# A change to a kernel

A Trainium2 kernel in Tile. Each change is traced through the code before it is run; then its result is given, and at the end why.

## The inputs

From the reference program:

~~~python
D_MODEL = 1024
BATCH = 1
SEQ = 256
DEPTH = 2
GRID_W = 64
CTX_LEN = 256
RWKV_HEAD = 64
RWKV_WIDTH = D_MODEL
RWKV_HEADS = RWKV_WIDTH // RWKV_HEAD
LORA_W = 64
LORA_A = 64
LORA_G = 160
GN_EPS = RWKV_HEAD * 1e-5
CONV_CH = D_MODEL
CONV_K = 31
PEER_HEADS = 8
PEER_NKEYS = 128
PEER_EXPERTS = PEER_NKEYS * PEER_NKEYS
PEER_QDIM = 256
PEER_HALF = PEER_QDIM // 2
PEER_TOPK = 16
PEER_CHUNK = 256
N_BRANCH = 2
NORM_EPS = 1e-6
LN_EPS = 1e-5
P_RWKV = 3 * RWKV_WIDTH + 2 * LORA_W + 2 * LORA_A + LORA_G
P_CONV = 2 * CONV_CH
P_GATE = N_BRANCH * D_MODEL
P_IN = P_RWKV + P_CONV + P_GATE
RWKV_SPLITS = (RWKV_WIDTH, 2 * RWKV_WIDTH, 3 * RWKV_WIDTH,
               3 * RWKV_WIDTH + LORA_W, 3 * RWKV_WIDTH + 2 * LORA_W,
               3 * RWKV_WIDTH + 2 * LORA_W + LORA_A, 3 * RWKV_WIDTH + 2 * LORA_W + 2 * LORA_A)
kernel_name = 'hybrid_rwkv7_conformer_peer_flow_block'
~~~

The reference program's inputs, by name, type and shape:

~~~text
x: float32 [1, 256, 1024]
c: float32 [1, 1024]
ctx: float32 [1, 256, 1024]
c_ctx: float32 [1024]
ada_w: float32 [2, 1024, 6144]
ada_b: float32 [2, 6144]
norm1_g: float32 [2, 1024]
norm2_g: float32 [2, 1024]
w_in: float32 [2, 1024, 7584]
shift_mu: float32 [2, 2, 3488]
w0: float32 [2, 2, 1024]
w2: float32 [2, 2, 64, 1024]
a0: float32 [2, 2, 1024]
a2: float32 [2, 2, 64, 1024]
g2: float32 [2, 160, 1024]
k_k: float32 [2, 1024]
k_a: float32 [2, 1024]
r_k: float32 [2, 16, 64]
lnx_g: float32 [2, 1024]
lnx_b: float32 [2, 1024]
w_oA: float32 [2, 1024, 1024]
conv_w: float32 [2, 31, 1024]
cnorm_g: float32 [2, 1024]
cnorm_b: float32 [2, 1024]
w_oB: float32 [2, 1024, 1024]
gate_b: float32 [2, 2048]
w_out: float32 [2, 1024, 1024]
w_q: float32 [2, 1024, 2048]
sub_keys: float32 [2, 8, 2, 128, 128]
peer_u: float32 [2, 16384, 1024]
peer_v: float32 [2, 16384, 1024]
final_g: float32 [1024]
~~~

## The kernel

This version passes the check below. Parts that the changes do not touch are left out, as marked.

~~~python
from contextlib import ExitStack
import numpy as np
import concourse.bass as bass
import concourse.tile as tile
from concourse import mybir
from concourse._compat import with_exitstack
F32 = mybir.dt.float32
FR = mybir.dt.float32r
U32 = mybir.dt.uint32
I32 = mybir.dt.int32
AF = mybir.ActivationFunctionType
OP = mybir.AluOpType
AX = mybir.AxisListType
PSUM = bass.MemoryType.PSUM
DRAM = bass.MemoryType.DRAM
P = 128
D = 1024
KT = 8
SEQ = 256
HEAD = 64
CH = 64
NKEY = 128
NH = 8
TOPK = 16
# ... lines 25 to 44 left out
def constants():
    c = np.zeros((P, NCST), np.float32)
    def put(name, a):
        o, n = CST[name]
        c[: a.shape[0], o:o + n] = a.reshape(a.shape[0], n)
    put("ident", np.eye(P, dtype=np.float32))
# ... lines 51 to 58 left out
    put("maskq", ((a < b) & (a // 16 == b // 16)).astype(np.float32))
    put("maskb", (a // 16 == np.arange(2)[None]).astype(np.float32))
    put("iota", np.tile(np.arange(P, dtype=np.float32), (P, 1)))
    put("rst", np.tile((np.arange(256) % CH != 0).astype(np.float32), (P, 1)))
    return c
# ... lines 64 to 71 stand in the diff
def body(ctx: ExitStack, tc: tile.TileContext, I, out):
    nc = tc.nc
    pe, act, dve, pool, sp = nc.tensor, nc.scalar, nc.vector, nc.gpsimd, nc.sync
    mm = pe.matmul
    const = ctx.enter_context(tc.tile_pool(name="const", bufs=1))
    wst = ctx.enter_context(tc.tile_pool(name="wst", bufs=2))
    dram = ctx.enter_context(tc.tile_pool(name="dram", bufs=1, space=DRAM))
# ... lines 79 to 82 left out
    ident, bdones, maskw, maska, maskd, maskq, maskb, iota, rst = (C(n) for n in (
        "ident", "bdones", "maskw", "maska", "maskd", "maskq", "maskb", "iota", "rst"))
    heads = (slice(0, 64), slice(64, 128))
# ... lines 86 to 92 left out
    def new_x(src, sl=slice(0, 512)):
# ... lines 94 to 101 left out
    def split(src, hi, lo, eng=None):
# ... lines 103 to 108 left out
    def split_w(src, n=P, pool_w=wst):
# ... lines 110 to 113 left out
    def load_w(src, pool_w=wst):
# ... lines 115 to 118 left out
        (wh, wl), (xh, xl) = w, x
# ... lines 120 to 129 left out
    def seqs(ap):
        return ap.rearrange("p (s t) -> p s t", t=SEQ)
# ... lines 132 to 149 left out
    def ada(l, nt, sil, pool_s, pool_w=wst, wtag="wraw", wbufs=2):
        _, V, mod, _ = LAYER[l]
        s0 = 0 if l == 0 or nt < 16 else 1
# ... lines 153 to 158 left out
    def mod_scale(l, i, ks=slice(0, KT)):
# ... lines 160 to 163 left out
        s0 = l * i
# ... lines 165 to 169 left out
        mm(ps, ones, sq, start=k == 0, stop=k == KT - 1)
# ... lines 171 to 174 left out
    for l in range(2):
        _, _, mod, AB = LAYER[l]
        both = l == 0
        full = slice(0, 512)
        lat = slice(256, 512)
        em = full if both else lat
        EN = em.stop - em.start
        def norm_mod(tmp, sl, which, hi, lo, before=lambda k: None):
# ... lines 183 to 185 left out
                t = tmp.tile([P, 512], F32, tag="nt", name="nt")
# ... lines 187 to 200 left out
        with tc.tile_pool(name="ps1", bufs=2, space=PSUM) as ps1, tc.tile_pool(name="t1", bufs=2) as t1:
            if l == 0:
# ... lines 203 to 221 left out
                sp.dma_start(LAYER[1][0], I["vec"][1, :, 0:56])
                ssq = ps1.tile([P, 512], F32, tag="mm", name="ssq")
                for k in range(KT):
                    sq = t1.tile([P, 512], F32, tag="sq", name="sq")
                    sum_sq(ssq, sq, k, full)
                norm_mod(t1, full, 0, hhi, hlo, before)
            else:
                norm_mod(t1, full, 0, hhi, hlo)
        vec = const.tile([P, NVEC], F32, tag="vec", name="vec")
        sp.dma_start(vec, I["vec"][l])
        V = vec_of(vec)
        c0 = const.tile([P, 28], F32, tag="c0", name="c0")
        dve.tensor_tensor(c0, V("mu0", 0, 28), V("mu1", 0, 28), op=OP.add)
        dve.tensor_scalar(c0, c0, -1.0, 1.0, op0=OP.mult, op1=OP.add)
        oka = const.tile([P, 8], F32, tag="oka", name="oka")
        dve.tensor_scalar(oka, V("k_a", 0, 8), -1.0, 1.0, op0=OP.mult, op1=OP.add)
        h = (hhi, hlo)
        if l:
            xsrc = dram.tile([P, KT, 512], F32, name="xd")
            sp.dma_start(xsrc[:, :, lat], X[:, :, lat])
        xs.close()
        with tc.tile_pool(name="psR", bufs=1, space=PSUM) as pr, tc.tile_pool(name="rw", bufs=1) as rw:
            Tn = rw.tile([P, 16, 16], F32, name="Tn")
# ... lines 245 to 251 stand in the diff
            def proj(nt, sl, tag="mm"):
                n = sl.stop - sl.start
                w = load_w(I["w_main"][l, nt])
                ps = pr.tile([P, 512], F32, tag=tag, name="pj", bufs=2)
                dense(ps[:, :n], wk(w), xk(h, sl))
                return ps
            def shift(ps, col, n, o, np_=P):
                act.activation(o[:np_, :n], ps[:np_, :n], AF.Copy, scale=c0[:np_, col:col + 1])
                os, pv = seqs(o[:np_, :n]), seqs(ps[:np_, :n])
                dve.scalar_tensor_tensor(os[:, :, 1:], pv[:, :, :SEQ - 1], V("mu0", col)[:np_], os[:, :, 1:],
                                         op0=OP.mult, op1=OP.add)
                dve.scalar_tensor_tensor(os[:, :, :SEQ - 1], pv[:, :, 1:], V("mu1", col)[:np_], os[:, :, :SEQ - 1],
# ... lines 264 to 275 stand in the diff
                return rw.tile([P, 512], F32, tag="tmp", name=name, bufs=6)
            wa = {}
            for nt, nm in ((24, "w"), (25, "a")):
                ps = proj(nt, full)
                z = tmp("z" + nm)
                shift(ps, nt, 512, z)
                if nm == "w":
                    act.activation(z, z, AF.Tanh)
                xs2 = [rw.tile([P, 512], FR, name=f"{nm}x{d}") for d in range(2)]
                for d, hs in enumerate(heads):
                    split(z[hs], xs2[d][hs], xs2[d][heads[1 - d]])
                wa[nm] = xs2
            def dense_g(nt, sl, out):
                return dense_w(load_w(I["w_main"][l, nt]), sl, out)
            def dense_w(w, sl, out, m=P, x=h):
                n = sl.stop - sl.start
                (wh, wl), (xh, xl) = wk(w, m), xk(x, sl)
                ps = pr.tile([P, 512], F32, tag="dn", name="dn", bufs=2)
                for k in range(KT):
# ... lines 295 to 301 stand in the diff
                padc = rw.tile([P, 286], F32, tag="padc", name="padc")
                acc = rw.tile([P, 512], F32, tag="tx", name="acc")
                ux = rw.tile([P, SEQ], F32, tag="ux", name="ux")
                sg = rw.tile([P, 512], F32, tag="to", name="csg")
                pp = []
                yield from dense_g(34 + j, em, pp)
                act.activation(sg[:, :EN], pp[0][:, :EN], AF.Sigmoid)
                yield
                yield from dense_g(26 + j, em, pp)
                p1 = pp[1]
                if both:
                    pool.memset(padc[:, 0:15], 0.0)
                    pool.memset(padc[:, 271:286], 0.0)
                    dve.tensor_tensor(padc[:, 15:271], p1[:, 0:256], sg[:, 0:256], op=OP.mult)
                dve.tensor_tensor(ux, p1[:, EN - 256:EN], sg[:, EN - 256:EN], op=OP.mult)
# ... lines 317 to 319 left out
            def conv_sum(j):
                padc, acc, ux = CV.pop(j)
                cw = lambda k: V("conv_w", j * 31 + k)
                dve.tensor_scalar(acc[:, 256:512], ux, cw(15), None, op0=OP.mult)
                for i, o in enumerate((-3, -2, -1, 1, 2, 3)):
# ... lines 325 to 329 left out
                if both:
                    dve.tensor_scalar(acc[:, 0:256], padc[:, 0:256], cw(0), None, op0=OP.mult)
                    for k in range(1, 31):
                        dve.scalar_tensor_tensor(acc[:, 0:256], padc[:, k:k + 256], cw(k), acc[:, 0:256],
                                                 op0=OP.mult, op1=OP.add)
# ... lines 335 to 338 left out
            def gate(i):
                ps = []
                yield from dense_g(42 + i, em, ps)
                o = rw.tile([P, 512], F32, tag="gt", name="gt")
# ... lines 343 to 345 left out
            def lora_g(i):
                n = (128, 32)[i]
                raw = wst.tile([P, KT, P], F32, tag="wraw", name="wraw", bufs=2)
                sp.dma_start(raw[:, :, :n], I["w_g1"][l, :, :, i * P:i * P + n])
                ps = []
                yield from dense_w(split_w(raw[:, :, :n], n), em, ps, n)
                o = rw.tile([P, 512], F32, tag="gt", name="gz")
                shift(ps[0], 26 + i, EN, o, n)
                act.activation(o[:n, :EN], o[:n, :EN], AF.Sigmoid)
                act.dma_start(g1d[:n, i, em], o[:n, :EN])
                yield
# ... lines 357 to 368 stand in the diff
                        if i == 0:
                            first = x
                        else:
                            dve.tensor_tensor(a[:, :, em], (first if i == 1 else a)[:, :, em], x[:, :, em], op=OP.add)
                            yield
                    dve.tensor_tensor(a[:, 0, em], a[:, 0, em], a[:, 1, em], op=OP.add)
                    ps = pr.tile([P, 512], F32, tag="dn", name="lnp", bufs=2)
                    mm(ps[:, :EN], ones, a[:, 0, em], start=True, stop=True)
                    out.append(ps)
                    yield
                ps = []
                yield from total(lambda i: cv[i], ps)
                mu = tmp("mu")
                act.activation(mu[:, em], ps[0][:, :EN], AF.Copy, scale=1.0 / D)
                yield
                for k in range(KT):
                    x = cv[k // 2][:, k % 2, em]
                    dve.tensor_tensor(x, x, mu[:, em], op=OP.subtract)
# ... lines 387 to 393 stand in the diff
                yield from total(square, ps)
                rs = tmp("rs")
                act.activation(rs[:, em], ps[1][:, :EN], AF.Sqrt, bias=eps[:, 2:3], scale=1.0 / D)
                dve.reciprocal(rs[:, em], rs[:, em])
                yield
# ... lines 399 to 404 left out
            def conv_split():
                cv = CV.pop("out")
                chi = hp.tile([P, KT, 512], FR, tag="hi", name="chi")
                clo = hp.tile([P, KT, 512], FR, tag="lo", name="clo")
                CV["hl"] = (chi, clo)
                for k in range(KT):
                    split(cv[k // 2][:, k % 2, em], chi[:, k, :EN], clo[:, k, :EN])
                    yield
            def yb(n):
                g = tmp("gy")
                sp.dma_start(g[:, :EN], gtd[:, 8 + n, em])
                ps = []
                yield from dense_w(load_w(I["w_oB"][l, n]), slice(0, EN), ps, x=CV["hl"])
                dve.tensor_tensor(g[:, :EN], g[:, :EN], ps[0][:, :EN], op=OP.mult)
                pool.dma_start(gtd[:, 8 + n, em], g[:, :EN])
                yield
            def g2_load():
                g = CV["g"] = []
# ... lines 423 to 429 stand in the diff
                    sp.dma_start(z[:n, :EN], g1d[:n, i, em])
                    gh, gl = (rw.tile([P, 512], FR, tag=x, name="g1" + x, bufs=2) for x in "kr")
                    split(z[:n, :EN], gh[:n, :EN], gl[:n, :EN])
                    g.append((n, wh, wl, gh, gl))
                    yield
            def gg(j):
                if j == 0:
                    CV["o"] = [hp.tile([P, KT, 512], FR, tag=x, name="o" + x) for x in ("hi", "lo")]
                og = tmp("og")
                sp.dma_start(og[:, :EN], ogd[:, j, em])
                ps = pr.tile([P, 512], F32, tag="dn", name="gp", bufs=2)
                js = slice(j * P, j * P + P)
                for i, (n, wh, wl, gh, gl) in enumerate(CV["g"]):
                    mm(ps[:, :EN], wh[:n, js], gh[:n, :EN], start=i == 0, stop=False)
                    mm(ps[:, :EN], wh[:n, js], gl[:n, :EN], start=False, stop=False)
                    mm(ps[:, :EN], wl[:n, js], gh[:n, :EN], start=False, stop=i == 1)
                    yield
                dve.tensor_tensor(og[:, :EN], og[:, :EN], ps[:, :EN], op=OP.mult)
                split(og[:, :EN], *(o[:, j, :EN] for o in CV["o"]))
                yield
            def ada_early():
# ... lines 451 to 457 stand in the diff
                    sp.dma_start(t, I["c"][s:s + 1].to_broadcast([P, D]))
                    act.activation(t, t, AF.Silu)
                    sil.append(t)
                yield
                for nt in range(16, 16 + ADA_EARLY):
                    ada(0, nt, sil, pl)
                    yield
# ... lines 465 to 471 stand in the diff
                    shift(ps[0], nt, sl.stop - sl.start, x[:, sl])
                    res.append(x)
                    yield
                PRJ[j] = res
            def lora(j, up):
                js = slice(j * P, j * P + P)
                for nm in ("w", "a"):
                    wr = rw.tile([P, 2, P], F32, tag="lw", name="lw", bufs=1)
                    for hs in heads:
                        pool.dma_start(wr[hs], I[nm + "2"][l, :, :, js])
                    wh = rw.tile([P, 2, P], FR, tag="lwh", name="lwh", bufs=1)
                    wl = rw.tile([P, P], FR, tag="lwl", name="lwl", bufs=1)
                    act.copy(wh, wr)
                    for d, hs in enumerate(heads):
                        dve.tensor_sub(wl[hs], wr[hs, d], f32(wh)[hs, d])
                    for d, hs in enumerate(heads):
                        x = wa[nm][d]
                        ps = pr.tile([P, 512], F32, tag="mm", name="up", bufs=2)
                        mm(ps, wh[:, d], x, start=True, stop=False)
                        mm(ps, wl[hs], x[hs], start=False, stop=True)
                        s = tmp("s" + nm)
                        act.activation(s, ps, AF.Sigmoid, bias=V(nm + "0" + "fb"[d], j))
                        up[nm, d] = s
                        yield W_LORA
            def head_rms(sq, n, epsv, name, tag, out):
                nb = n // P
                cp = pr.tile([P, 4, 2], F32, tag=tag, name=name + "c", bufs=2)
                for b in range(nb):
                    mm(cp[:, b], sq[:, b * P:b * P + P], bdones[:, 0:P:64], start=True, stop=True)
                rc = rw.tile([P, 4, 2], F32, tag="rc" + tag, name=name + "r", bufs=2)
                if epsv is None:
                    act.activation(rc[:, :nb], cp[:, :nb], AF.Sqrt)
                    dve.tensor_scalar(rc[:, :nb], rc[:, :nb], 1e-12, None, op0=OP.max)
                else:
                    act.activation(rc[:, :nb], cp[:, :nb], AF.Sqrt, bias=epsv, scale=1.0 / HEAD)
                dve.reciprocal(rc[:, :nb], rc[:, :nb])
                yield W_RMS
                bc = pr.tile([P, 512], F32, tag=tag, name=name + "b", bufs=2)
                for b in range(nb):
                    rb = rw.tile([P, 2, HEAD], F32, tag="rb" + tag, name=name + "x")
                    dve.tensor_copy(rb, rc[:, b].unsqueeze(2).to_broadcast([P, 2, HEAD]))
# ... lines 513 to 519 stand in the diff
                q = tmp("q")
                act.activation(q, k, AF.Square, scale=V("k_k", j))
                yield from lora(j, up)
                rn = []
                yield from head_rms(q, 512, None, "rn", "mm", rn)
# ... lines 525 to 531 stand in the diff
                def c4(x):
                    return x.rearrange("p s (c t) -> p s c t", t=CH)
                def c22(x):
                    return x.rearrange("p s (m q t) -> p s m q t", q=2, t=CH)
                for d in range(2):
                    sg, a = up["w", d], up["a", d]
                    E = rw.tile([P, 8, CH + 1], F32, tag="E", name="E")
                    pool.memset(E[:, :, 0:1], 1.0)
                    cs = tmp("cs")
                    for s in range(2):
                        ss = slice(s * 256, s * 256 + 256)
                        dve.tensor_tensor_scan(cs[:, ss], rst, sg[:, ss] if d == 0 else sg[:, ss][:, ::-1], 0.0,
                                               op0=OP.mult, op1=OP.add)
                    csv = cs.rearrange("p (c t) -> p c t", t=CH)
                    act.activation(E[:, :, 1:], csv, AF.Exp, scale=-DECAY)
                    em_ = cs
# ... lines 548 to 555 stand in the diff
                    kd = tmp("kd")
                    dve.tensor_scalar(kd, a, V("k_a", j), oka[:, j:j + 1], op0=OP.mult, op1=OP.add)
                    nb = a
                    dve.scalar_tensor_tensor(nb, kk, -1.0, a, op0=OP.mult, op1=OP.mult)
                    yield W_VEC
                    bkv = bk.rearrange("p (s m) q t -> p s m q t", s=2)
                    dve.tensor_tensor(bkv[:, :, :, 1:3], c22(dv(nb)), c22(seqs(em_)), op=OP.mult)
                    yield W_VEC
                    dve.tensor_tensor(cv(kr[:, :, 0]), c4(dv(kk)), cv(E[:, :, 0:CH]), op=OP.mult)
# ... lines 565 to 567 left out
                    cs0 = em.start // CH
                    dve.tensor_tensor(bkv[:, :, :, 0::3], c22(dv(kd)), c22(seqs(em_)), op=OP.mult)
                    yield W_VEC
                    dve.tensor_tensor(cv(kr[:, cs0:, 1]), c4(dv(r, em)), cv(E[:, cs0:, 1:]), op=OP.mult)
                    yield W_VEC
# ... lines 573 to 583 stand in the diff
                dve.scalar_tensor_tensor(ks[:, em], ks[:, em], V("r_k", j), r[:, em], op0=OP.mult, op1=OP.mult)
# ... lines 585 to 591 stand in the diff
                    return rw.tile([P, 16, n], F32, tag="q" + (tag or name), name=name)
                def pt(name):
                    return pr.tile([P, 16, 32], F32, tag="mm", name=name, bufs=2)
                quads = [slice(q, q + 32) for q in (0, 64, 32, 96)]
                lo_ = [slice(0, 32), slice(64, 96)]
                hi_ = [slice(32, 64), slice(96, 128)]
                bcast = lambda m: m[:, None, :].to_broadcast([P, 16, 32])
                pd = pt("pd")
                for d in range(2):
                    for c in range(8):
                        for b in range(2):
                            for hh, hs in enumerate(heads):
# ... lines 604 to 611 stand in the diff
                dve.transpose(XR, Dq.rearrange("p c (b s) -> p s b c", b=2))
                yield W_SMALL
                dve.tensor_tensor(Xs, XR[:, :, 0:16], XR[:, :, 16:32], op=OP.add)
                dve.tensor_tensor(Dg, pd, bcast(maskd), op=OP.mult)
                yield W_SMALL
                po_ = pt("po")
                for d in range(2):
                    for c in range(8):
                        for hh, hs in enumerate(heads):
                            mm(po_[lo_[hh], d * 8 + c], BK[d][hs, c // 2, 1 + c % 2, 0:32], KR[d][hs, c, 0, 32:64],
# ... lines 622 to 624 left out
                for x in lo_:
                    act.copy(Of[x], po_[x])
                ex = extra()
                prod = sq("prod", tag="Dq").rearrange("p a b -> p (a b)")
                for t in range(1, 16):
                    pv = prod[:, :t * t].rearrange("p (j i) -> p j i", j=t)
                    dve.tensor_tensor(pv, Xs[:, t, None, 0:t].to_broadcast([P, t, t]),
                                      Tn[:, 0:t, 0:t].rearrange("p i j -> p j i"), op=OP.mult)
                    dve.tensor_reduce(Tn[:, t, 0:t], pv, axis=AX.X, op=OP.add)
                    yield W_TRI
                Tx, Ty = sq("Tx", tag="XR"), sq("Ty", tag="Dq")
                for b in range(2):
                    bs = slice(16 * b, 16 * b + 16)
# ... lines 638 to 667 left out
                for u in range(16):
                    for hh in range(2):
                        mm(pq[hi_[hh], u], Of[lo_[hh], u], T32[lo_[hh], u], start=True, stop=True)
                    if u % MU == MU - 1:
                        yield W_MRG * MU / 2
                for x in hi_:
                    act.copy(PB[x], pq[x])
                yield W_SMALL
                for x in lo_:
                    act.copy(TT[x, :, 0:32], Td[x])
                yield W_SMALL
                pq = pt("m5")
                for u in range(16):
                    for hh in range(2):
                        mm(pq[lo_[hh], u], PB[hi_[hh], u], Td[hi_[hh], u], start=True, stop=True)
                    if u % MU == MU - 1:
                        yield W_MRG * MU / 2
                for x in lo_:
                    act.copy(TT[x, :, 32:64], pq[x])
                yield W_SMALL
                for x in hi_:
                    act.copy(TT[x, :, 32:64], Td[x])
                yield W_SMALL
# ... lines 691 to 811 stand in the diff
                dve.scalar_tensor_tensor(xc[:, em], mp_[:, :EN], -1.0 / HEAD, o[:, em], op0=OP.mult, op1=OP.add)
                sq = rw.tile([P, 512], F32, tag="to", name="osq")
                act.activation(sq[:, em], xc[:, em], AF.Square)
                yield
                rs = []
                yield from head_rms(sq[:, em], EN, eps[:, 1:2], "gn", "mm", rs)
                dve.tensor_tensor(xc[:, em], xc[:, em], rs[0], op=OP.mult)
                yield
                dve.tensor_scalar(xc[:, em], xc[:, em], V("lnx_g", j), V("lnx_b", j), op0=OP.mult, op1=OP.add)
                yield
                dve.tensor_tensor(xc[:, em], xc[:, em], bon[:, em], op=OP.add)
                pool.dma_start(ogd[:, j, em], xc[:, em])
                yield
            jobs = []
            def job(gen, t0, t1, n, *needs):
                jobs.append([t0, t1, n, gen, needs, 0])
                return len(jobs) - 1
            def step(i):
                t0, t1, n, gen, needs, k = jobs[i]
                for d in needs if k == 0 else ():
                    while jobs[d][3] is not None:
# ... lines 833 to 838 left out
            def due(i):
                t0, t1, n, gen, needs, k = jobs[i]
                return t0 + (t1 - t0) * min(1.0, k / n)
            NF = 4 * W_LORA + 2 * W_RMS + 15 * W_TRI + 15 * W_VEC + 12 * W_SMALL + 32 * W_MRG * 2 + 3.2
            pj, fj, cj = {}, {}, {}
# ... lines 844 to 847 left out
            job(conv_sum(0), 0, 0.5, 19, cv0)
# ... lines 849 to 853 left out
            t, gi, prev = 0.0, 0, None
            for a, j in order:
# ... lines 856 to 865 left out
                prev = job(g, t, t1, 8 * n, *([] if prev is None else [prev]))
                if a == "p":
                    pj[j] = prev
                elif a == "c":
                    lastc = job(conv_sum(j), t1, t1 + 0.5, 19, prev)
# ... lines 871 to 888 stand in the diff
                    break
                step(min(live, key=due))
        with tc.tile_pool(name="psO", bufs=1, space=PSUM) as po, tc.tile_pool(name="op", bufs=1) as op_:
            def t(name, bufs=2):
                return op_.tile([P, EN], F32, tag=name, name=name, bufs=bufs)
            loc = slice(0, EN)
            def ada_next(n):
                for _ in range(min(n * (1 - l), len(aq))):
                    ada(0, aq.pop(0), sil, op_, op_, "araw", 3)
            aq = list(range(16 + ADA_EARLY, 40))
            sil = ada_start(op_) if l == 0 else None
            ohi, olo = CV["o"]
            mhi = op_.tile([P, KT, EN], FR, name="mhi")
            mlo = op_.tile([P, KT, EN], FR, name="mlo")
            for n in range(8):
                ga, yb_ = t("ga"), t("yb")
                sp.dma_start(ga, gtd[:, n, em])
                sp.dma_start(yb_, gtd[:, 8 + n, em])
# ... lines 907 to 910 left out
                dve.tensor_tensor(ga, ga, yb_, op=OP.add)
# ... lines 912 to 917 left out
                ps = po.tile([P, 512], F32, tag="mm", name="ops", bufs=2)
# ... lines 919 to 931 left out
        TB = 32
# ... lines 933 to 935 left out
        with tc.tile_pool(name="psS", bufs=1, space=PSUM) as pps, tc.tile_pool(name="pw", bufs=1) as pw:
            hl = pw.tile([P, KT, 2, EN], FR, name="hl")
            class _TP:
                @staticmethod
                def tile(shape, dt, tag, name):
                    return pw.tile([P, EN], dt, tag="ge", name=name, bufs=4 if both else 6)
# ... lines 942 to 952 left out
            def times_h(ps, w, n):
                wh, wl = w
                for k in range(KT):
                    first, last = k == 0, k == KT - 1
# ... lines 957 to 1030 left out
            pp = Rt.enter_context(tc.tile_pool(name="psP", bufs=1, space=PSUM))
            pq = Rt.enter_context(tc.tile_pool(name="pq", bufs=1))
# ... lines 1033 to 1071 left out
            def route(tt):
# ... lines 1073 to 1108 left out
                wt = wG if own else pq.tile([P, NH, TOPK], F32, tag="wt", name="wt")
# ... lines 1110 to 1136 left out
            def gates(tb):
                Gs = pq.tile([P, P, TB], F32, tag="Gs", name="Gs", bufs=2)
                def build(t4):
                    t0 = tb * TB + t4 * 4
                    B = pq.tile([P, 4, P], F32, tag="ob", name="ob", bufs=2)
# ... lines 1142 to 1148 left out
                    A_ = pq.tile([P, 4, P], F32, tag="s", name="oa", bufs=2)
# ... lines 1150 to 1154 left out
                nb = build(0)
                for t4 in range(TB // 4):
                    A_, B = nb
                    if t4 + 1 < TB // 4:
                        nb = build(t4 + 1)
# ... lines 1160 to 1204 left out
            def vstage(e, first, last):
                (ah, al), (vh, vl) = A_of.pop(e), V_of.pop(e)
                for t in range(NDT):
                    ts = slice(t * P, t * P + P)
# ... lines 1209 to 1274 left out
    with tc.tile_pool(name="tf", bufs=2) as tf:
# ... lines 1276 to 1342 left out
~~~

## The check

Each version is built for the chip and then run in the instruction-level simulator with its race detector on. The run must end, and the outputs must be finite and agree with the reference within bounds. A version can fail by a data race, a semaphore race, a deadlock, NaN or inf, wrong values, a read of memory that it has not written, or a refusal by the build. The simulator fills memory that was never written with NaN and refuses most reads of bytes that still belong to an earlier tile. Tile gives a tile its slot at its first write; tiles of one tag take their slots in the order in which the code first writes them, while other ready work may be reordered; a deadlock over slots is found when the kernel is built.

## Change 1, to the kernel above

~~~diff
--- before.py
+++ after.py
@@ -64,8 +64,10 @@
 W_VEC, W_SMALL, W_LORA, W_RMS, W_TRI, W_MRG = 0.3, 0.15, 0.5, 0.5, 1.2, 0.11
 FRONT, LEAD, DENSE = 0.94, 1.0, 7.5
 LN0, LN1, OUT0, OUT1 = 7.0, 7.5, 7.6, 8.3
-MU = 4
+MU = 16
+KY = 4
 ADA_PE = 8
+KRB, BKB = 3, 4
 ADA_EARLY = 8
 GATHER = (128, 0)
 @with_exitstack
@@ -245,7 +247,7 @@
             pool.memset(Tn, 0.0)
             pool.memset(Tn.rearrange("p a b -> p (a b)")[:, 0:256:17], 1.0)
             TTs = []
-            for i in range(3):
+            for i in range(2):
                 tt = rw.tile([P, 16, 64], F32, name=f"TT{i}")
                 pool.memset(tt, 0.0)
                 TTs.append(tt)
@@ -264,12 +266,12 @@
                                          op0=OP.mult, op1=OP.add)
             VS = []
             for i in range(4):
-                vt = rw.tile([P, 2, P], F32, name=f"VS{i}")
+                vt = rw.tile([P, 2, 2, P], F32, name=f"VS{i}")
                 pool.memset(vt, 0.0)
                 VS.append(vt)
             WT = []
             for i in range(2):
-                wt = rw.tile([P, 2, 2, 2, 64], F32, name=f"WT{i}")
+                wt = rw.tile([P, 2, 4, 2, 64], F32, name=f"WT{i}")
                 pool.memset(wt, 0.0)
                 WT.append(wt)
             def tmp(name, n=512):
@@ -295,7 +297,7 @@
                     mm(ps[:m, :n], wh(k), xh(k), start=k == 0, stop=False)
                     mm(ps[:m, :n], wh(k), xl(k), start=False, stop=False)
                     mm(ps[:m, :n], wl(k), xh(k), start=False, stop=k == KT - 1)
-                    if k < KT - 1:
+                    if k % KY == KY - 1 and k < KT - 1:
                         yield
                 out.append(ps)
             def conv(j):
@@ -357,12 +359,12 @@
             def conv_ln():
                 cv = []
                 for i in range(4):
-                    c_ = rw.tile([P, 8, 2, CH], F32, tag="KR", name="cln", bufs=6).rearrange("p a b t -> p (a b t)")
+                    c_ = rw.tile([P, 8, 2, CH], F32, tag=("KR", "BK")[i == 3], name="cln", bufs=(KRB, BKB)[i == 3]).rearrange("p a b t -> p (a b t)")
                     cv.append(c_.rearrange("p (k t) -> p k t", k=2))
                     pool.dma_start(cv[i][:, :, em], cvd[:, 2 * i:2 * i + 2, em])
                 yield
                 def total(parts, out):
-                    a = rw.tile([P, 8, 2, CH], F32, tag="BK", name="cls", bufs=6).rearrange("p a b t -> p (a b t)")
+                    a = rw.tile([P, 8, 2, CH], F32, tag="BK", name="cls", bufs=BKB).rearrange("p a b t -> p (a b t)")
                     a = a.rearrange("p (k t) -> p k t", k=2)
                     for i in range(4):
                         x = parts(i)
@@ -387,7 +389,7 @@
                     if k % 2:
                         yield
                 def square(i):
-                    q = rw.tile([P, 8, 2, CH], F32, tag="BK", name="clq", bufs=6).rearrange("p a b t -> p (a b t)")
+                    q = rw.tile([P, 8, 2, CH], F32, tag="BK", name="clq", bufs=BKB).rearrange("p a b t -> p (a b t)")
                     q = q.rearrange("p (k t) -> p k t", k=2)
                     act.activation(q[:, :, em], cv[i][:, :, em], AF.Square)
                     return q
@@ -423,7 +425,7 @@
                 for i, (r0, n) in enumerate(((0, 128), (128, 32))):
                     raw = wst.tile([P, KT, P], F32, tag="wraw", name="g2r", bufs=2).rearrange("p k n -> p (k n)")
                     sp.dma_start(raw[:n], I["g2"][l, r0:r0 + n])
-                    wh, wl = (rw.tile([P, D], FR, tag="BK", name="g2" + x, bufs=6) for x in "hl")
+                    wh, wl = (rw.tile([P, D], FR, tag="BK", name="g2" + x, bufs=BKB) for x in "hl")
                     split(raw[:n], wh[:n], wl[:n])
                     yield
                     z = tmp("z")
@@ -451,7 +453,7 @@
                 class pl:
                     @staticmethod
                     def tile(shape, dt, tag, name):
-                        return rw.tile(shape, dt, tag="KR", name=name, bufs=6)
+                        return rw.tile(shape, dt, tag="KR", name=name, bufs=KRB)
                 sil = []
                 for s in range(2):
                     t = pl.tile([P, D], F32, "KR", "sil")
@@ -465,7 +467,7 @@
             PRJ = {}
             def project(j):
                 res = []
-                for nm, nt, sl, nb in (("k", 8 + j, full, 2), ("r", j, em, 2), ("v", 16 + j, full, 3)):
+                for nm, nt, sl, nb in (("k", 8 + j, full, 2), ("r", j, em, 2), ("v", 16 + j, full, 2)):
                     x = rw.tile([P, 512], F32, tag=nm, name=nm, bufs=nb)
                     ps = []
                     yield from dense_g(nt, sl, ps)
@@ -513,7 +515,25 @@
                     mm(bc[:, b * P:b * P + P], rb.rearrange("p h t -> p (h t)"), ident, start=True, stop=True)
                 yield W_RMS
                 out.append(bc[:, :n])
-            RDY = {}
+            EE = {}
+            SPL = []
+            for g in range(4):
+                SPL.append({n: dram.tile([8, P, 2, 2, w], F32, tag=f"{n}d{g}", name=n + "d") for n, w in
+                            (("kr", 128), ("bk", 128), ("bt", 128), ("tt", 64))})
+                SPL[g]["vt"] = dram.tile([4, P, 2, 2, P], F32, tag=f"vtd{g}", name="vtd")
+            bond = dram.tile([8, P, 512], F32, tag="bond", name="bond")
+            def spill(nm, j, d, src):
+                pool.dma_start(SPL[j // 2][nm][:, :, j % 2, d].rearrange("c q n -> q c n"), src)
+            def turn_over(nm, j, d, srcs):
+                for i in range(0, len(srcs), 4):
+                    n = min(4, len(srcs) - i)
+                    tr = pr.tile([P, 4, P], F32, tag="mm", name="tr", bufs=2)
+                    for m in range(n):
+                        pe.transpose(tr[:, m], srcs[i + m], ident)
+                    t = rw.tile([P, 4, P], F32, tag="bt", name="bt", bufs=2)
+                    act.copy(t[:, :n], tr[:, :n])
+                    pool.dma_start(SPL[j // 2][nm][i:i + n, :, j % 2, d].rearrange("c q n -> q c n"), t[:, :n])
+                    yield W_SMALL
             def front(j):
                 k, r, v = PRJ.pop(j)
                 up = {}
@@ -525,7 +545,9 @@
                 kk = tmp("kk")
                 dve.scalar_tensor_tensor(kk, k, V("k_k", j), rn[0], op0=OP.mult, op1=OP.mult)
                 yield W_VEC
-                ee = rw.tile([P, 2, 8], F32, tag="ee", name="ee", bufs=3)
+                if j % 2 == 0:
+                    EE[j // 2] = rw.tile([P, 2, 2, 8], F32, tag="ee", name="ee", bufs=3)
+                ee = EE[j // 2][:, j % 2]
                 KR, BK, kds = [], [], []
                 def cv(ap):
                     return ap.rearrange("p (s c) t -> p s c t", c=4)
@@ -548,8 +570,8 @@
                     act.activation(em_, cs, AF.Exp, scale=DECAY)
                     act.copy(ee[:, d], E[:, :, CH])
                     yield W_VEC
-                    kr = rw.tile([P, 8, 2, CH], F32, tag="KR", name="KR", bufs=6)
-                    bk = rw.tile([P, 4, 4, CH], F32, tag="BK", name="BK", bufs=6)
+                    kr = rw.tile([P, 8, 2, CH], F32, tag="KR", name="KR", bufs=KRB)
+                    bk = rw.tile([P, 4, 4, CH], F32, tag="BK", name="BK", bufs=BKB)
                     def dv(ap, sl=full):
                         x = seqs(ap[:, sl])
                         return x if d == 0 else x[:, :, ::-1]
@@ -573,11 +595,24 @@
                     KR.append(kr)
                     BK.append(bk)
                     kds.append(kd)
-                TT = TTs[j % 3]
-                bon = rw.tile([P, 512], F32, tag="bon", name="bon", bufs=2)
-                RDY[j] = (KR, BK, v, ee, bon, TT)
-                yield from solve(KR, BK, TT, lambda: bonus(j, kds, r, v, bon))
-            def bonus(j, kds, r, v, bon):
+                    if both:
+                        spill("kr", j, d, kr.rearrange("p c i t -> p c (i t)"))
+                    else:
+                        pool.dma_start(SPL[j // 2]["kr"][4:, :, j % 2, d].rearrange("c q n -> q c n"),
+                                       kr[:, 4:].rearrange("p c i t -> p c (i t)"))
+                        pool.dma_start(SPL[j // 2]["kr"][:4, :, j % 2, d, 0:64].rearrange("c q n -> q c n"), kr[:, :4, 0])
+                    b8 = bk.rearrange("p m (i q) t -> p (m i) (q t)", i=2)
+                    spill("bk", j, d, b8)
+                    yield from turn_over("bt", j, d, [b8[:, c] for c in range(7)])
+                vr = rw.tile([P, 512], F32, tag="vr", name="vr", bufs=1)
+                act.copy(seqs(vr), seqs(v)[:, :, ::-1])
+                for d, x in enumerate((v, vr)):
+                    yield from turn_over("vt", j, d, [x[:, i * P:i * P + P] for i in range(4)])
+                TT = TTs[j % 2]
+                yield from solve(KR, BK, TT, lambda: bonus(j, kds, r, v))
+                for d in range(2):
+                    spill("tt", j, d, TT[:, d * 8:d * 8 + 8])
+            def bonus(j, kds, r, v):
                 ks = kds[0]
                 dve.tensor_tensor(ks[:, em], kds[0][:, em], kds[1][:, em], op=OP.add)
                 yield W_VEC
@@ -585,7 +620,9 @@
                 yield W_VEC
                 bp = pr.tile([P, 512], F32, tag="mm", name="bp", bufs=2)
                 mm(bp[:, :EN], bdones, ks[:, em], start=True, stop=True)
+                bon = tmp("bon")
                 dve.tensor_tensor(bon[:, em], bp[:, :EN], v[:, em], op=OP.mult)
+                pool.dma_start(bond[j, :, em], bon[:, em])
                 yield W_VEC
             def solve(KR, BK, TT, extra):
                 def sq(name, n=32, tag=None):
@@ -604,8 +641,8 @@
                                 q, cs = hh * 64 + 32 * b, slice(32 * b, 32 * b + 32)
                                 mm(pd[q:q + 32, d * 8 + c], BK[d][hs, c // 2, 1 + c % 2, cs], KR[d][hs, c, 0, cs],
                                    start=True, stop=True)
-                        if c % 2 == 1:
-                            yield 0.25
+                        if c % 4 == 3:
+                            yield 0.5
                 Dq, Dg, Of = sq("Dq"), sq("Dg"), sq("Of")
                 dve.tensor_tensor(Dq, pd, bcast(maskq), op=OP.mult)
                 XR, Xs = sq("XR"), sq("Xs", 16)
@@ -691,121 +728,129 @@
                 next(ex)
                 yield W_SMALL
             OY = {}
-            def chain(j):
-                KR, BK, v, ee, bon, TT = RDY.pop(j)
-                vr = rw.tile([P, 512], F32, tag="vr", name="vr", bufs=1)
-                act.copy(seqs(vr), seqs(v)[:, :, ::-1])
-                vd = (v, vr)
-                oY = rw.tile([P, 512], F32, tag="oY", name="oY", bufs=2)
-                OY[j] = (oY, bon)
-                dh = [(d, hs) for d in range(2) for hs in heads]
+            def chain(g):
+                pairs = range(2)
+                ee = EE.pop(g)
+                oY = rw.tile([P, 2, 512], F32, tag="oY", name="oY", bufs=1)
+                for p in pairs:
+                    OY[2 * g + p] = oY[:, p]
                 mw3 = maskw.rearrange("p (i t) -> p i t", t=64)
                 em_at = lambda c: both or c >= 4
-                def wprod(c, h, wps):
-                    hs, half = heads[h], heads[c % 2]
-                    wp = wps[h] = pr.tile([P, 2, 2, 2, 64], F32, tag=f"wp{h}", name="wp")[:, 0]
-                    for d in range(2):
-                        bk = BK[d][hs, c // 2].rearrange("p q t -> p (q t)")
-                        if em_at(c):
-                            mm(wp[:, d], bk[:, c % 2 * P:c % 2 * P + P], KR[d][hs, c], start=True, stop=True)
-                        else:
-                            mm(wp[half, d, 0], bk[:, c % 2 * 192:c % 2 * 192 + 64], KR[d][hs, c, 0], start=True, stop=True)
-                def wmask(c, h, wps):
+                pd = [(p, d) for p in pairs for d in range(2)]
+                KR, BK, BT, TT = {}, {}, {}, {}
+                def load(c):
+                    sl = SPL[g]
+                    kr = KR[c] = rw.tile([P, 2, 2, 2, 64], F32, tag="ckr", name="ckr", bufs=3)
+                    if em_at(c):
+                        sp.dma_start(kr.rearrange("q p d i t -> q p d (i t)"), sl["kr"][c])
+                    else:
+                        sp.dma_start(kr[:, :, :, 0], sl["kr"][c, :, :, :, 0:64])
+                    BK[c] = rw.tile([P, 2, 2, P], F32, tag="cbk", name="cbk", bufs=2)
+                    sp.dma_start(BK[c], sl["bk"][c])
+                    x = heads[c % 2]
+                    sp.dma_start(VS[c % 4][x], sl["vt"][c // 2, x])
+                    TT[c] = rw.tile([P, 2, 2, 64], F32, tag="ctt", name="ctt", bufs=2)
+                    sp.dma_start(TT[c], sl["tt"][c])
+                    if c < 7:
+                        BT[c] = rw.tile([P, 2, 2, P], F32, tag="BV", name="BV", bufs=2)
+                        sp.dma_start(BT[c], sl["bt"][c])
+                def wprod(c, p):
+                    half = heads[c % 2]
+                    wp = pr.tile([P, 4, 2, 64], F32, tag="wp", name="wp")
+                    for h, hs in enumerate(heads):
+                        for d in range(2):
+                            bk = BK[c][hs, p, d]
+                            if em_at(c):
+                                mm(wp[:, h * 2 + d], bk, KR[c][hs, p, d], start=True, stop=True)
+                            else:
+                                mm(wp[half, h * 2 + d, 0], bk[:, c % 2 * 64:c % 2 * 64 + 64], KR[c][hs, p, d, 0],
+                                   start=True, stop=True)
+                    return wp
+                def wmask(c, p, wp):
                     W = WT[c % 2]
                     m = mw3[:, 0:2] if c % 2 == 0 else mw3[:, 2:0:-1]
-                    wp = wps[h]
                     if em_at(c):
-                        dve.tensor_tensor(W[:, h], wp, m[:, None].to_broadcast([P, 2, 2, 64]), op=OP.mult)
+                        dve.tensor_tensor(W[:, p], wp, m[:, None].to_broadcast([P, 4, 2, 64]), op=OP.mult)
                     else:
                         x = heads[c % 2]
-                        dve.tensor_tensor(W[x, h, :, 0], wp[x, :, 0], m[x, None, 0].to_broadcast([64, 2, 64]), op=OP.mult)
-                BVs = {}
-                def trans(c):
-                    for i in range(2 - c % 2):
-                        BVs[c + i, 0] = VS[(c + i) % 4]
-                    tr = pr.tile([P, 4, P], F32, tag="tr", name="tr")
-                    for d in range(2):
-                        bk = BK[d][:, c // 2].rearrange("p q t -> p (q t)")
-                        if c < 7:
-                            pe.transpose(tr[:, d], bk[:, c % 2 * P:c % 2 * P + P], ident)
-                        if c % 2 == 0:
-                            pe.transpose(tr[:, 2 + d], vd[d][:, c * CH:c * CH + P], ident)
-                    if c % 2 == 0:
-                        for i, ts in enumerate(heads):
-                            act.copy(BVs[c + i, 0][ts], tr[ts, 2:4])
-                    if c < 7:
-                        BVs[c, 1] = rw.tile([P, 2, P], F32, tag="BV", name="BV", bufs=2)
-                        act.copy(BVs[c, 1], tr[:, 0:2])
-                wps = {}
-                for h in range(2):
-                    wprod(0, h, wps)
-                    wmask(0, h, wps)
-                trans(0)
-                yield
-                S = None
-                for c in range(8):
-                    last = c == 7
-                    VSc, BKc = BVs.pop((c, 0)), BVs.pop((c, 1), None)
-                    W, sah = WT[c % 2], heads[1 - c % 2]
-                    p1 = pr.tile([P, 4, 2, 64], F32, tag="p1", name="p1")
+                        dve.tensor_tensor(W[x, p, :, 0], wp[x, :, 0], m[x, None, 0].to_broadcast([64, 4, 64]), op=OP.mult)
+                def times_w(o, c, i, alone):
+                    for n, (p, d) in enumerate(pd):
+                        for h, hs in enumerate(heads):
+                            l_, r_ = WT[c % 2][:, p, h * 2 + d, i], VS[c % 4][:, p, d, hs]
+                            if i:
+                                l_, r_ = r_, l_
+                            mm(o[hs, p, d], l_, r_, start=n == 0, stop=alone and n == 3)
+                def times_s(o, c, i, S):
+                    for n, (p, d) in enumerate(pd):
+                        for hs in heads:
+                            l_, r_ = KR[c][hs, p, d, i], S[hs, p, d]
+                            if i:
+                                l_, r_ = r_, l_
+                            mm(o[hs, p, d], l_, r_, start=False, stop=n == 3)
+                load(0)
+                for p in pairs:
+                    wmask(0, p, wprod(0, p))
+                load(1)
+                yield
+                S = {0: None}
+                for c in range(9):
+                    yc = c - 1 if c and em_at(c - 1) else None
+                    last = c >= 7
+                    if c < 8:
+                        bs = pr.tile([P, 2, 2, 2, 64], F32, tag="p1", name="p1")
+                        times_w(bs[:, 0], c, 0, S[c] is None)
+                    if yc is not None:
+                        y = pr.tile([P, 2, 2, 64], F32, tag="p3", name="p3")
+                        times_w(y, yc, 1, S[yc] is None)
+                    if c < 8 and S[c] is not None:
+                        times_s(bs[:, 0], c, 0, S[c])
+                    if yc is not None and S[yc] is not None:
+                        times_s(y, yc, 1, S[yc])
+                    if c < 8:
+                        B = rw.tile([P, 2, 2, 64], F32, tag="B", name="B", bufs=2)
+                        act.copy(B, bs[:, 0])
                     if not last:
-                        wn = {}
-                        wprod(c + 1, 0, wn)
-                    for d in range(2):
-                        for h, hs in enumerate(heads):
-                            mm(p1[hs, 0, d], W[:, h, d, 0], VSc[:, d, hs], start=True, stop=S is None)
-                        if S is not None:
-                            for hs in heads:
-                                mm(p1[hs, 0, d], KR[d][hs, c, 0], S[hs, d], start=False, stop=True)
-                    B = rw.tile([P, 2, 64], F32, tag="B", name="B", bufs=2)
-                    act.copy(B, p1[:, 0])
+                        wmask(c + 1, 0, wprod(c + 1, 0))
+                    if yc is not None:
+                        s0, t0 = yc // 4 * SEQ, yc % 4 * CH
+                        for d, ov in ((0, oY[:, :, s0 + t0:s0 + t0 + CH]),
+                                      (1, oY[:, :, s0 + SEQ - CH - t0:s0 + SEQ - t0][:, :, ::-1])):
+                            if yc % 4 < 2:
+                                act.copy(ov, y[:, :, d])
+                            else:
+                                dve.tensor_tensor(ov, ov, y[:, :, d], op=OP.add)
+                    if c < 6:
+                        load(c + 2)
+                    yield
+                    if c == 8:
+                        break
+                    sa = pr.tile([P, 2, 2, 64], F32, tag="p2", name="p2")
+                    for p, d in pd:
+                        for hs in heads:
+                            mm(sa[hs, p, d], TT[c][hs, p, d], B[hs, p, d], start=True, stop=True)
                     if not last:
-                        wmask(c + 1, 0, wn)
-                        wprod(c + 1, 1, wn)
-                    yield
-                    for d, hs in dh:
-                        mm(p1[hs, 1, d], TT[hs, d * 8 + c], B[hs, d], start=True, stop=True)
+                        wp = wprod(c + 1, 1)
                     for h, hs in enumerate(heads):
-                        (dve.tensor_copy if h else act.copy)(VSc[sah, :, hs], p1[hs, 1])
+                        (dve.tensor_copy if h else act.copy)(VS[c % 4][heads[1 - c % 2], :, :, hs], sa[hs])
                     if not last:
-                        wmask(c + 1, 1, wn)
-                        if c % 2 == 0:
-                            trans(c + 1)
+                        wmask(c + 1, 1, wp)
                     yield
                     if not last:
-                        st = p1[:, 3]
-                        for d in range(2):
+                        for p, d in pd:
                             for hs in heads:
-                                mm(st[hs, d], BKc[:, d, hs], VSc[:, d, hs], start=True, stop=True)
-                        Sn = rw.tile([P, 2, 64], F32, tag="S", name="S", bufs=3)
-                        if S is not None:
-                            dve.tensor_tensor(Sn, st, S, op=OP.add)
-                        dve.tensor_tensor(Sn, st if S is None else Sn,
-                                          ee[:, :, c].unsqueeze(2).to_broadcast([P, 2, 64]), op=OP.mult)
-                        if c % 2:
-                            trans(c + 1)
+                                mm(bs[hs, 1, p, d], BT[c][:, p, d, hs], VS[c % 4][:, p, d, hs], start=True, stop=True)
+                        Sn = rw.tile([P, 2, 2, 64], F32, tag="S", name="S", bufs=3)
+                        if S[c] is not None:
+                            dve.tensor_tensor(Sn, bs[:, 1], S[c], op=OP.add)
+                        dve.tensor_tensor(Sn, bs[:, 1] if S[c] is None else Sn,
+                                          ee[:, :, :, c].unsqueeze(3).to_broadcast([P, 2, 2, 64]), op=OP.mult)
+                        S[c + 1] = Sn
                         yield
-                    if em_at(c):
-                        y = p1[:, 2]
-                        for d in range(2):
-                            if S is not None:
-                                for hs in heads:
-                                    mm(y[hs, d], S[hs, d], KR[d][hs, c, 1], start=True, stop=False)
-                            for h, hs in enumerate(heads):
-                                mm(y[hs, d], VSc[:, d, hs], W[:, h, d, 1], start=S is None, stop=True)
-                        s0, t0 = c // 4 * SEQ, c % 4 * CH
-                        for d, ov in ((0, oY[:, s0 + t0:s0 + t0 + CH]),
-                                      (1, oY[:, s0 + SEQ - CH - t0:s0 + SEQ - t0][:, ::-1])):
-                            if c % 4 < 2:
-                                act.copy(ov, y[:, d])
-                            else:
-                                dve.tensor_tensor(ov, ov, y[:, d], op=OP.add)
-                        yield
-                    if not last:
-                        S = Sn
             def tail(j):
-                oY, bon = OY.pop(j)
-                o = oY
+                o = OY.pop(j)
+                bon = tmp("bl")
+                sp.dma_start(bon[:, em], bond[j, :, em])
                 mp_ = pr.tile([P, 512], F32, tag="mm", name="mu", bufs=2)
                 mm(mp_[:, :EN], bdones, o[:, em], start=True, stop=True)
                 xc = rw.tile([P, 512], F32, tag="tx", name="xc")
@@ -871,18 +916,19 @@
                 t = t1
             for j in range(1, 8):
                 fj[j] = job(front(j), FRONT * (j - 1), FRONT * j, NF, pj[j], fj[j - 1])
-            for j in range(8):
-                cj[j] = job(chain(j), j, j + 1, 32 if both else 28, fj[j], *([cj[j - 1]] if j else []))
-                tl = job(tail(j), j + 1, j + 1.35, 6, cj[j], *([tl] if j else []))
+            for g in range(4):
+                cj[g] = job(chain(g), 2 * g + 1, 2 * g + 3, 25, fj[2 * g], fj[2 * g + 1], *([cj[g - 1]] if g else []))
+                for j in (2 * g, 2 * g + 1):
+                    tl = job(tail(j), 2 * g + 3, 2 * g + 3.35, 6, cj[g], *([tl] if j else []))
             cl = job(conv_ln(), LN0, LN1, 20, lastc)
-            cs = job(conv_split(), LN1, LN1 + 0.1, 8, cl, prev)
+            cs = cs_ = job(conv_split(), LN1, LN1 + 0.1, 8, cl, prev)
             for n in range(8):
                 cs = job(yb(n), OUT0 + n * (OUT1 - OUT0) / 8, OUT0 + (n + 1) * (OUT1 - OUT0) / 8, 8, cs)
-            gl_ = job(g2_load(), OUT0, OUT0 + 0.2, 4, cl)
+            gl_ = job(g2_load(), OUT0, OUT0 + 0.2, 4, cs_)
             for j in range(8):
                 cs = job(gg(j), OUT1 + j * 0.02, OUT1 + j * 0.02 + 0.02, 3, cs, gl_, tl)
             if both:
-                job(ada_early(), OUT0, OUT1, 1 + ADA_EARLY, cl)
+                job(ada_early(), OUT0, OUT1, 1 + ADA_EARLY, cs_)
             while True:
                 live = [i for i in range(len(jobs)) if jobs[i][3] is not None]
                 if not live:
~~~

### Trace

1. Hunks in order.
- Constants: `MU` 4→16; new `KY`, `KRB=3`, `BKB=4`.
- `TTs` 3→2. `VS` becomes [P,2,2,P], `WT` [P,2,4,2,64].
- `dense_w` yields every fourth k.
- `conv_ln`, `square`, `g2_load`, `ada_early`: KR has 3 slots, BK has 4.
- `v` has 2 buffers.
- New DRAM tiles `SPL`, `bond`; `spill`, `turn_over` (PSUM tag mm, SBUF tag bt).
- `front` spills KR, BK, transposed BK and V, and TT; `bonus` writes `bond`.
- `solve` yields less often.
- `chain(g)` handles two j at once: tags ckr, cbk, ctt, BV; PSUM wp, p1, p2, p3. `tail` reads `bond`.
- Jobs: four chains; `g2_load` and `ada_early` now need `cs_`.

2. PSUM count. Old: mm 2, dn 2, wp0, wp1, tr, p1 = 8 banks. New: mm 2, dn 2, wp, p1, p2, p3 = 8. `bs` is 2·2·2·64 = 512 fp32, one bank; `wp` is 4·2·64 = 512, one bank. It fits.

3. SBUF, KiB per partition. Added: VS 4, WT 4, BV 2, B 1, S 1.5, ckr 6, cbk 4, ctt 2, bt 4 = 28.5. Removed: one TT 4, KR 12, BK 8, v 2, bon 4 = 30. oY stays at 4 and ee grows by bytes. The pool does not grow.

4. Are all spilled bytes written before `load`? `b8[:, c]` is 128 wide and both q pairs are written, so bk is whole. bt is written for c = 0..6 and loaded under `if c < 7`. vt has 4 blocks of 128 times; `sl["vt"][c // 2, x]` takes the half of chunk c. tt uses `d * 8 + c`, as the old chain did. At l=1, kr for c<4 gets only columns 0:64, and `load` reads `0:64` there. `bond` and its read both use `em`. Closed.

5. Does the non-em branch pick the right columns? The old offset was `c % 2 * 192` in 256; inside the 128-wide chunk of odd c that is 192−128 = 64, which is `c % 2 * 64`. It agrees.

6. Slots in the chain. At c=0, `load(2)` wants a third ctt while TT[0] and TT[1] hold both, and TT[0] is read later by `mm(sa[hs, p, d], TT[c]...`. Could that lock? That matmul needs TT[0] and B only; B comes from `bs`, not from load(2). The DMA waits while sa proceeds. BV is alike: its release needs VS[0] and BT[0]. cbk: BK[0] was last read before the loop, leaving BK[1] and BK[2]. ckr: at c=3, chunk 2 is read by `times_s(y, ...)` before `load(5)`, leaving 3, 4, 5. No cycle.

7. Delayed y. At c=4, y of chunk 3 reads WT[1], VS[3], S[3]. `wmask(5, 0, ...)`, which overwrites WT[1], comes after `times_w(y, ...)`. VS[3] is next loaded with chunk 7 at c=5. S has 3 buffers for S[3], S[4], S[5]. At c=8 only y of chunk 7 runs, with S[7] set at c=6. Order holds.

8. Accumulation bits. `start=n == 0` is issued once per head half, on partitions 0–63 and 64–127. By the Trainium skill's PSUM page it clears the bank over the written quadrants, so n = 1..3 with start False first overwrite, then `times_s` adds. `bs[:, 1]` starts later clear bits, not the data of `bs[:, 0]`, and B has already been copied. Values hold.

9. Outer slots. `cv` takes KR 3 and BK 1; `a` takes one BK and two remain for q, with at most two q live (`first` and x). `g2_load` needs four BK and waits for `cs_`, when cv[3] is done. `sil` takes two KR, leaving one for `ada`, whose body is left out. oY has one buffer; chain(g+1) waits on tails of g, which do not need chain(g+1). No cycle shows.

10. Row tiles on PE. The old `wprod` gave each head its own bank: `tag=f"wp{h}"`. The new one writes one bank: `wp = pr.tile([P, 4, 2, 64], F32, tag="wp"...)`. For c=0, p=0, l=0 the issue order is:
- h=0: `mm(wp[:, 0], BK[0][0:64,...], KR[0][0:64,...])`, then wp[:, 1];
- h=1: `mm(wp[:, 2], BK[0][64:128,...], KR[0][64:128,...])`, then wp[:, 3].
Each has K=64, 128 output partitions and 128 columns. The first pair sits on array rows 0–63, the second on rows 64–127, and all write all four quadrants of one bank.

11. Does anything order the second against the third? Both are on PE, so Tile adds queue order only. The Trainium skill's tensor-engine page says that matmuls in different row groups overlap, starting about 4 ns apart. Its PSUM page says different row tiles must not write one bank at the same time, that software must prevent it, and that such writes into one bank × quadrant raise a collision. Different columns do not help: the collision is by bank × quadrant. No read, wait or other instruction stands between wp[:, 1] and wp[:, 2]. The suspicion is not closed.

12. Do other new matmuls share this? `times_s` and `sa` use rows `hs` and write partitions `hs`: different quadrants. `times_w` and the state product use K=128. In `solve`, `pd` rows `hs` go to quadrants `hh * 64 + 32 * b`, which differ by head. Only `wprod` crosses. In its non-em branch, `wp[half, h * 2 + d, 0]` has both heads on the same half, so it crosses too, at every c<4 of l=1.

13. Weighing. Addresses, slots, written bytes and masks close. The merged wp bank is met in the first `wprod` of the first chain and on any schedule that issues its four matmuls together. The forecast is a PSUM bank conflict between two PE row tiles; the remaining doubt is whether the detector models overlap inside PE.

Verdict before the run: it fails with a data race (chance of passing: 33 in 100).

### Result

The version failed with a data race.

~~~text
PsumBankConflict: PSUM bank conflict (core 0): PE WRITE(wp_2372) and the earlier PE WRITE(wp_2372) both use PSUM bank 4, partitions 0-31, and nothing orders them: the earlier instruction is PE instruction #1057 and engine PE is only synchronized with PE instructions through #933. PSUM collision: two Tensor Engine matmuls from different row tiles (stationary operands at SBUF partitions 0 and 64, tiling mode 64x128) write the same PSUM bank quadrant (partitions 0-127 and 0-127) without ordering. The PE array runs different row tiles of one tiling mode concurrently; on trn2 this is NRT error 1004 (PSUM_COLLISION) at 4 or more fp32 columns per matmul and silently wrong sums at 1-2 columns.
Prior Instruction I-2374 :  PE Matmult out=[dt.float32@wp_2372_set+128:[[512, 128], [1, 128]]] in=[dt.float32@ckr_2363_set+128:[[512, 64], [1, 128]], dt.float32@cbk_2365_set+128:[[512, 64], [1, 128]]] start_tensor_calc=True stop_tensor_calc=True tile_size=(64, 128) tile_position=(0, 0) 
Current Instruction I-2375 :  PE Matmult out=[dt.float32@wp_2372_set+256:[[512, 128], [1, 128]]] in=[dt.float32@ckr_2363_set+32768:[[512, 64], [1, 128]], dt.float32@cbk_2365_set+32768:[[512, 64], [1, 128]]] start_tensor_calc=True stop_tensor_calc=True tile_size=(64, 128) tile_position=(64, 0) 
~~~

## Trying a fix

Steps 10 and 11 found this: `wp_2372` in bank 4 is step 10's tile, and I-2374 and I-2375, at row positions 0 and 64, are its second and third matmuls. With all eight banks used, each `wp` tile must hold one head, both pairs, so its slot wait separates the row tiles.

~~~diff
--- before.py
+++ after.py
@@ -755,28 +755,27 @@
                         BT[c] = rw.tile([P, 2, 2, P], F32, tag="BV", name="BV", bufs=2)
                         sp.dma_start(BT[c], sl["bt"][c])
-                def wprod(c, p):
-                    half = heads[c % 2]
+                def wprod(c, h):
+                    hs, half = heads[h], heads[c % 2]
                     wp = pr.tile([P, 4, 2, 64], F32, tag="wp", name="wp")
-                    for h, hs in enumerate(heads):
-                        for d in range(2):
-                            bk = BK[c][hs, p, d]
-                            if em_at(c):
-                                mm(wp[:, h * 2 + d], bk, KR[c][hs, p, d], start=True, stop=True)
-                            else:
-                                mm(wp[half, h * 2 + d, 0], bk[:, c % 2 * 64:c % 2 * 64 + 64], KR[c][hs, p, d, 0],
-                                   start=True, stop=True)
+                    for p, d in pd:
+                        bk = BK[c][hs, p, d]
+                        if em_at(c):
+                            mm(wp[:, p * 2 + d], bk, KR[c][hs, p, d], start=True, stop=True)
+                        else:
+                            mm(wp[half, p * 2 + d, 0], bk[:, c % 2 * 64:c % 2 * 64 + 64], KR[c][hs, p, d, 0],
+                               start=True, stop=True)
                     return wp
-                def wmask(c, p, wp):
+                def wmask(c, h, wp):
                     W = WT[c % 2]
                     m = mw3[:, 0:2] if c % 2 == 0 else mw3[:, 2:0:-1]
                     if em_at(c):
-                        dve.tensor_tensor(W[:, p], wp, m[:, None].to_broadcast([P, 4, 2, 64]), op=OP.mult)
+                        dve.tensor_tensor(W[:, h], wp, m[:, None].to_broadcast([P, 4, 2, 64]), op=OP.mult)
                     else:
                         x = heads[c % 2]
-                        dve.tensor_tensor(W[x, p, :, 0], wp[x, :, 0], m[x, None, 0].to_broadcast([64, 4, 64]), op=OP.mult)
+                        dve.tensor_tensor(W[x, h, :, 0], wp[x, :, 0], m[x, None, 0].to_broadcast([64, 4, 64]), op=OP.mult)
                 def times_w(o, c, i, alone):
                     for n, (p, d) in enumerate(pd):
                         for h, hs in enumerate(heads):
-                            l_, r_ = WT[c % 2][:, p, h * 2 + d, i], VS[c % 4][:, p, d, hs]
+                            l_, r_ = WT[c % 2][:, h, p * 2 + d, i], VS[c % 4][:, p, d, hs]
                             if i:
                                 l_, r_ = r_, l_
@@ -790,6 +789,6 @@
                             mm(o[hs, p, d], l_, r_, start=False, stop=n == 3)
                 load(0)
-                for p in pairs:
-                    wmask(0, p, wprod(0, p))
+                for h in range(2):
+                    wmask(0, h, wprod(0, h))
                 load(1)
                 yield
~~~

Each `wp` tile now receives matmuls from one row tile. The next head takes the single slot only after `wmask` on VectorE has read the previous tile, so the two row tiles are ordered, in the non-em branch too. Bank count and `WT` size are unchanged, and `times_w` reads the swapped indices. A second fault, in the spills, the delayed y or the long accumulation groups, could have been hidden, but the trace closes those, so a pass is likelier. Chance of passing: 77 in 100.

The patched version passed the check.

The run confirms that one head per `wp` tile ends the conflict and that no other fault shows; on a chip the patched version was not run. The patch cures the fault: both heads' products can no longer overlap on PE, which is what it gives up. "must hold one head" is too strong: a wait between the heads would do too. `y` and `sa` fill half a bank each; sharing one would free a second `wp` bank.

## Why change 1 failed

The deciding rule is on the Trainium skill's PSUM page: different row tiles must not write one bank × quadrant at once, and software must order them. Before the change, `tag=f"wp{h}"` gave each head its own bank. The same page says that a chip would be harmed: error 1004 at 4 or more fp32 columns, and these matmuls write 128, or 64 in the other branch.

The trace in hindsight. Step 10 decided it by setting the row halves beside the single `wp` bank; step 11 rejected both queue order and disjoint columns. The bank count of step 2, and the 28.5 KiB added against 30 KiB removed in step 3, recount correctly.

The result settles the doubt in step 13 over whether the detector models overlap inside PE. Step 12's crossing in the non-em branch has the same cause; the patched version lacks it too, since its `wprod` takes one head per tile and the next tile waits for the slot. Step 9 left `ada` open because its body is left out; the patched version's pass shows no deadlock there.

To carry over. When a change packs matmul outputs into fewer PSUM banks, list each matmul's stationary start partition and output quadrants. Two K=64 products of one tiling mode from partitions 0 and 64 need separate banks, separate quadrants or an ordering, even with disjoint columns.
